# A change to a kernel

A Trainium2 kernel in Tile for eight cores. Each change is traced through the code before it is run; then its result is given, and at the end why.

## The inputs

From the reference program:

~~~python
D_MODEL = 1024
BATCH = 1
SEQ = 1024
DEPTH = 1
N_MIXERS = 2
FNET_GROUPS = 8
FNET_GROUP_DIM = D_MODEL // FNET_GROUPS
DIFF_HEADS = 8
DK = D_MODEL // (2 * DIFF_HEADS)
DV = 2 * DK
QK_WIDTH = DIFF_HEADS * 2 * DK
V_WIDTH = DIFF_HEADS * DV
Q_BLOCK = 128
ALIBI_MAX_BIAS = 8.0
D_FF = 2816
CONV_WIDTH = 3
LN_EPS = 1e-5
ALPHA = (2.0 * DEPTH) ** 0.25
BETA = (8.0 * DEPTH) ** -0.25
kernel_name = "hybrid_fnet_diffattn_encoder"
_drawn_inputs = setup_float32
def setup_float32(seed: int = 0) -> dict:
    key = jax.random.key(0)
    keys = iter(jax.random.split(key, 64))
    def nrm(shape, scale):
        return jax.random.normal(next(keys), shape, jnp.float32) * scale
    def gain(n):
        return 1.0 + nrm((n,), 0.02)
    d = {}
    d["x"] = nrm((BATCH, SEQ, D_MODEL), 1.0)
    d["c"] = nrm((BATCH, D_MODEL), 1.0)
    def ada(prefix):
        d[prefix + "ada_w"] = nrm((D_MODEL, 6 * D_MODEL), 0.5 * D_MODEL ** -0.5)
        d[prefix + "ada_b"] = nrm((6 * D_MODEL,), 0.01)
    def ln(name):
        d[name + "_g"] = gain(D_MODEL)
        d[name + "_b"] = nrm((D_MODEL,), 0.01)
    def ffn(prefix):
        d[prefix + "ffn_w_up"] = nrm((D_MODEL, 2 * D_FF), BETA * D_MODEL ** -0.5)
        d[prefix + "ffn_conv_w"] = nrm((CONV_WIDTH, 2 * D_FF), CONV_WIDTH ** -0.5)
        d[prefix + "ffn_conv_b"] = nrm((2 * D_FF,), 0.01)
        d[prefix + "ffn_w_down"] = nrm((D_FF, D_MODEL), BETA * D_FF ** -0.5)
    ada("l0_")
    d["l0_fnet_w_out"] = nrm((D_MODEL, D_MODEL), BETA * D_MODEL ** -0.5)
    ln("l0_ln_mix")
    ffn("l0_")
    ln("l0_ln_ffn")
    ada("l1_")
    w_qk = nrm((D_MODEL, 2 * QK_WIDTH), D_MODEL ** -0.5)
    w_v = nrm((D_MODEL, V_WIDTH), BETA * D_MODEL ** -0.5)
    d["l1_attn_w_in"] = jnp.concatenate([w_qk, w_v], axis=1)
    d["l1_attn_lambda_q1"] = nrm((DK,), 0.1)
    d["l1_attn_lambda_k1"] = nrm((DK,), 0.1)
    d["l1_attn_lambda_q2"] = nrm((DK,), 0.1)
    d["l1_attn_lambda_k2"] = nrm((DK,), 0.1)
    d["l1_attn_subln_g"] = gain(DV)
    d["l1_attn_w_out"] = nrm((V_WIDTH, D_MODEL), BETA * V_WIDTH ** -0.5)
    ln("l1_ln_mix")
    ffn("l1_")
    ln("l1_ln_ffn")
    return d
def setup_float32(seed=0):
    import zlib
    import numpy as np
    out = dict(_drawn_inputs(seed))
    spreads = {}
    factors = {'l0_ada_b': 8.0,
     'l0_ln_mix_g': 7.338,
     'l0_ln_mix_b': 14.852,
     'l0_ffn_conv_b': 64.0,
     'l0_ln_ffn_g': 8.004,
     'l0_ln_ffn_b': 16.336,
     'l0_ffn_w_up': 3.813,
     'l0_ffn_conv_w': 3.782,
     'l0_ffn_w_down': 3.751}
    for name, (base, spread) in spreads.items():
        noise = np.random.default_rng([zlib.crc32(name.encode()), seed]).standard_normal(out[name].shape)
        drawn = base * np.exp(spread * noise) if base else spread * noise
        out[name] = __import__('jax').numpy.asarray(drawn.astype(out[name].dtype))
    for name, factor in factors.items():
        out[name] = (out[name] * factor).astype(out[name].dtype)
    return out
def setup_inputs():
    return {k: jnp.asarray(v).astype(jnp.bfloat16) for k, v in setup_float32(0).items()}
~~~

## The kernel

This version passes the check below.

~~~python
import math
import numpy as np
import ml_dtypes
import concourse.bass as bass
from concourse import mybir
from concourse.libnrt import (
    TRN2_NUM_CORES_PER_NODE,
    PhysicalAddress,
    get_dma_mask_from_physical,
    logical_to_physical_core_id,
)
BF = mybir.dt.bfloat16
F32 = mybir.dt.float32
AF = mybir.ActivationFunctionType
OP = mybir.AluOpType
MESH = ("core_a", "core_b", "hbm")
G8 = [list(range(8))]
D = 1024
FF = 2816
FS = FF // 8
CH = [(0, 128), (128, 128)]
EPS = 1e-5
ALPHA = 2.0 ** 0.25
def input_shard_spec():
    return {"x": (None, MESH, None), "l0_ada_b": (None,)}
def _tables():
    s = np.arange(256)[:, None]
    m = np.arange(128)[None, :]
    ang = lambda k: 2 * np.pi * ((s * k) % 1024) / 1024
    blocks = []
    for r in (1, 3, 0, 2):
        c, sn = np.cos(ang(4 * m + r)), np.sin(ang(4 * m + r))
        if r == 0:
            sn[:, 0] = np.cos(ang(np.array([[512]])))[:, 0]
        blocks += [c, sn]
    seq = np.stack(blocks, axis=1).reshape(2, 128, 8, 128).transpose(1, 0, 2, 3)
    d = np.arange(128)
    a2 = 2 * np.pi * ((d[:, None] * d[None, :]) % 128) / 128
    norm = 1.0 / math.sqrt(1024 * 128)
    ch = np.concatenate([np.cos(a2) * norm, -np.sin(a2) * norm, np.sin(a2) * norm, np.eye(128)], axis=1)
    bf = ml_dtypes.bfloat16
    return np.ascontiguousarray(seq).astype(bf), ch.astype(bf)
def kernel(tc, ins, outs):
    nc = tc.nc
    seq_np, ch_np = _tables()
    seq_d = nc.inline_tensor(seq_np, name="dft_seq")
    ch_d = nc.inline_tensor(ch_np, name="dft_ch")
    NOSYNC = mybir.DependencyInfo(mybir.DependencyClass.NoSync, mybir.DependencyReason.DATA)
    SYNC = mybir.DependencyInfo(mybir.DependencyClass.Sync, mybir.DependencyReason.DATA)
    ET = mybir.EngineType
    with tc.sbuf_pool(name="sb", bufs=1) as p, tc.psum_pool(name="ps", bufs=1) as pp:
        T = lambda shape, dt, name, tag=None: p.tile(shape, dt, name=name, tag=tag or name)
        P = lambda shape, bank, name, dt=F32: pp.tile(shape, dt, name=name, tag=name, offset=bank * 2048)
        last = [None]
        after = [None]
        def load(out, in_):
            i = nc.sync.dma_start(out=out, in_=in_).ins
            if last[0] is not None:
                tc.add_manual_dep(i, last[0].name, NOSYNC, reason="load order")
            if after[0] is not None:
                tc.add_manual_dep(i, after[0].name, SYNC, reason="load start")
                after[0] = None
            last[0] = i
            return i
        hx = T([128, 8, 128], BF, "hx")
        fr = T([128, 8, 128], BF, "fr")
        ma = [T([128, 8, 3], F32, f"ma{i}") for i in range(2)]
        hall = [[T([128, 8, n, 64], BF, f"hall{a}{j}") for j, n in enumerate((2, 2, 4))] for a in range(2)]
        gr = [T([128, 8, 128], BF, f"gr{t}") for t in range(2)] + [T([128, 6, 128], BF, "gr2")]
        al = T([128, 4, 8, 256], BF, "al")
        def main(cc):
            sems = iter(cc.sems)
            def send(out, src, pattern, kind, **sizes):
                s = next(sems)
                inc = cc.remote_dma_broadcast_einops(out, src, remote_sem=s, **{kind: pattern}, sizes=sizes or None)
                return lambda: cc.wait_inc(s, inc, acquire=[out])
            A2A = ("R p S f -> S p R f", "rearrange")
            AG = ("R p f -> S p R f", "repeat")
            x = T([128, D], BF, "x")
            for h in range(2):
                nc.scalar.dma_start(out=x[:, h * 512:(h + 1) * 512], in_=ins["x"][0, :, h * 512:(h + 1) * 512])
            c8 = T([8, 128], BF, "c8")
            nc.scalar.dma_start(out=c8[:], in_=ins["c"][0].rearrange("(k p) -> k p", p=128))
            chm = T([128, 512], BF, "chm")
            nc.scalar.dma_start(out=chm[:], in_=ch_d[:, :])
            cd, ident = chm[:, 0:128], chm[:, 384:512]
            seq = T([128, 2, 8, 128], BF, "seq")
            eps_t = T([128, 2], F32, "eps_t")
            nc.vector.memset(eps_t[:, 0:1], EPS)
            nc.vector.memset(eps_t[:, 1:2], EPS / (ALPHA * ALPHA))
            warm = T([128, 2], F32, "warm")
            nc.scalar.activation(out=warm[:, 0:1], in_=eps_t[:, 0:1], func=AF.Sqrt)
            pid = nc.sync.partition_id()
            vpid = nc.vector.partition_id()
            ada = ins["l0_ada_w"].rearrange("(k p) n -> p k n", p=128)
            adb = ins["l0_ada_b"]
            aw = {}
            ab = [T([128, 3], BF, f"ab{i}") for i in range(2)]
            def load_ada(i, between=None):
                aw[i] = T([128, 8, 384], BF, f"aw{i}", tag="aw")
                for h in range(2):
                    if h and between:
                        load_gm(between)
                    load(aw[i][:, 4 * h:4 * h + 4], ada[:, 4 * h:4 * h + 4, bass.ds(pid * 384 + i * 3072, 384)])
                load(ab[i][:], adb[bass.ds(pid * 384 + i * 3072, 384)].rearrange("(q p) -> p q", p=128))
            load_ada(0)
            load(seq[:, :, 0:2], seq_d[:, :, 0:2])
            dz = T([128, 512], BF, "dz")
            nc.vector.memset(dz[:], 0.0)
            def spin(n, bank, rhs=None):
                if n == 0:
                    return
                t = P([128, 512], bank, f"spin{len(spins)}")
                spins.append(t)
                for _ in range(n):
                    nc.tensor.matmul(t[:], dz[:, 0:128], dz[:] if rhs is None else rhs, start=True, stop=True)
            spins = []
            spin(11, 7)
            st = T([128, 2, 6], F32, "st0")
            for h in range(2):
                nc.vector.bn_stats(out=st[:, h, :], in_=x[:, h * 512:(h + 1) * 512])
            mv0 = T([128, 2], F32, "mv0")
            rs0 = T([128, 1], F32, "rs0")
            nc.vector.bn_aggr(out=mv0[:], in_=st[:])
            nc.scalar.activation(out=rs0[:], in_=mv0[:, 1:2], func=AF.Sqrt, bias=eps_t[:, 0:1])
            nc.vector.reciprocal(out=rs0[:], in_=rs0[:])
            hn = T([128, D], BF, "hn")
            hn_i = nc.vector.tensor_scalar(out=hn[:], in0=x[:], scalar1=mv0[:, 0:1], scalar2=rs0[:], op0=OP.subtract, op1=OP.mult).ins
            wait_hx = send(hx[:], hn[:].rearrange("p (s f) -> p s f", s=8), *A2A)
            s8 = T([8, 128], BF, "s8")
            nc.scalar.activation(out=s8[:], in_=c8[:], func=AF.Silu)
            cps = P([128, 8], 6, "cps", BF)
            nc.tensor.transpose(cps[:], s8[:], chm[0:8, 384:392])
            cs = T([128, 8], BF, "cs")
            nc.scalar.copy(out=cs[:], in_=cps[:])
            nc.scalar.activation(out=warm[:, 0:1], in_=eps_t[:, 0:1], func=AF.Sqrt)
            rotf = T([128, 256], F32, "rotf")
            nc.scalar.copy(out=rotf[:, 0:128], in_=ident)
            nc.scalar.copy(out=rotf[:, 128:256], in_=ident)
            rot = lambda lanes: rotf[:, lanes:lanes + 128]
            after[0] = hn_i
            load(seq[:, :, 2:4], seq_d[:, :, 2:4])
            load(seq[:, :, 4:8], seq_d[:, :, 4:8])
            wo = T([128, 8, D], BF, "wo")
            wod = ins["l0_fnet_w_out"].rearrange("(g p) n -> p g n", p=128)
            def load_wo(*parts):
                for g, h0, *h1 in parts:
                    c = slice(512 * h0, 512 * (h1[0] if h1 else h0 + 1))
                    load(wo[:, g, c], wod[:, g, c])
            load_wo((0, 0, 2), (1, 0))
            def ada_matmuls(i, bank):
                mps = P([128, 3], bank, f"mps{i}")
                for q in range(3):
                    for k in range(8):
                        nc.tensor.matmul(mps[:, q:q + 1], aw[i][:, k, q * 128:(q + 1) * 128], cs[:, k:k + 1], start=(k == 0), stop=(k == 7))
                return mps
            def ada_vectors(i, mps):
                mo = T([128, 3], F32, f"mo{i}")
                mo_i = nc.vector.tensor_tensor(out=mo[:], in0=mps[:], in1=ab[i][:], op=OP.add).ins
                return ma[i][:].rearrange("p r q -> p (r q)"), send(ma[i][:], mo[:], *AG), mo_i
            mps = ada_matmuls(0, 7)
            spin(2, 6)
            wait_hx()
            he = T([128, 4, 128], BF, "he")
            ho = T([128, 4, 128], BF, "ho")
            nb = T([128, 2, 128], BF, "nb")
            hee = T([128, 2, 128], BF, "hee")
            heo = T([128, 2, 128], BF, "heo")
            nc.vector.tensor_tensor(out=ho[:], in0=hx[:, 0:4], in1=hx[:, 4:8], op=OP.subtract)
            nc.vector.tensor_tensor(out=nb[:], in0=hx[:, 6:8], in1=hx[:, 2:4], op=OP.subtract)
            ma1, wait_ma1, mo_i = ada_vectors(0, mps)
            after[0] = mo_i
            load_wo((1, 1), (2, 0, 2), (3, 0, 2), (4, 0, 2), (5, 0))
            nc.vector.tensor_tensor(out=he[:], in0=hx[:, 0:4], in1=hx[:, 4:8], op=OP.add)
            nc.vector.tensor_tensor(out=hee[:], in0=he[:, 0:2], in1=he[:, 2:4], op=OP.add)
            nc.vector.tensor_tensor(out=heo[:], in0=he[:, 0:2], in1=he[:, 2:4], op=OP.subtract)
            a_, b_ = ho[:, 0:2], ho[:, 2:4]
            Pt = T([128, 514], BF, "Pt")
            Qt = T([128, 514], BF, "Qt")
            nc.gpsimd.memset(Qt[:, 0:514:512], 0.0)
            C1, S1, C3, S3, C0, S0, C2, S2 = range(8)
            plans = [
                ("po", 0, [[(a_, C1), (nb, S1)], [(a_, C3), (b_, S3)]]),
                ("qo", 1, [[(a_, S1), (b_, C1)], [(a_, S3), (nb, C3)]]),
                ("ee", 2, [[(hee, C0)], [(hee, S0)]]),
                ("eo", 3, [[(heo, C2)], [(heo, S2)]]),
            ]
            sc1 = T([128, 1], F32, "sc1")
            shv = T([128, 1], BF, "shv")
            chs = T([128, 384], BF, "chs")
            for nm, bank, groups in plans:
                ps = P([128, 2, 128], bank, nm)
                for q, terms in enumerate(groups):
                    mm = [(src, tb, i) for src, tb in terms for i in range(2)]
                    for n, (src, tb, i) in enumerate(mm):
                        nc.tensor.matmul(ps[:, q, :], src[:, i, :], seq[:, i, tb, :], start=(n == 0), stop=(n == len(mm) - 1))
                t4 = lambda t: t[:, 0:512].rearrange("p (m q) -> p q m", q=4)
                if nm == "po":
                    nc.scalar.copy(out=t4(Pt)[:, 1::2, :], in_=ps[:])
                elif nm == "qo":
                    nc.vector.tensor_copy(out=t4(Qt)[:, 1::2, :], in_=ps[:])
                elif nm == "ee":
                    nc.vector.tensor_copy(out=Pt[:, 0:512:4], in_=ps[:, 0, :])
                    nc.vector.tensor_copy(out=Pt[:, 512:513], in_=ps[:, 1, 0:1])
                    nc.vector.tensor_copy(out=Qt[:, 4:512:4], in_=ps[:, 1, 1:128])
                else:
                    nc.scalar.copy(out=Pt[:, 2:512:4], in_=ps[:, 0, :])
                    nc.scalar.copy(out=Qt[:, 2:512:4], in_=ps[:, 1, :])
            wait_ma1()
            nc.vector.tensor_scalar(out=sc1[:], in0=ma1[:, bass.ds(vpid + 8, 1)], scalar1=1.0, scalar2=None, op0=OP.add)
            nc.vector.tensor_scalar(out=shv[:], in0=ma1[:, bass.ds(vpid, 1)], scalar1=1024.0, scalar2=None, op0=OP.mult)
            nc.vector.tensor_scalar(out=chs[:], in0=chm[:, 0:384], scalar1=sc1[:], scalar2=None, op0=OP.mult)
            fT = T([128, D], BF, "fT")
            fq = [P([128, 256], bank, f"fq{j}") for j, bank in enumerate((4, 6, 5, 7))]
            cols = (slice(0, 256), slice(256, 512), slice(512, 256, -1), slice(256, 0, -1))
            for j, sl in enumerate(cols):
                nc.tensor.matmul(fq[j][:], chs[:, 0:128], Pt[:, sl], start=True, stop=False)
                if j == 0:
                    nc.tensor.matmul(fq[0][:, 0:1], cd, shv[:], start=False, stop=False)
            for j, sl in enumerate(cols):
                nc.tensor.matmul(fq[j][:], chs[:, 128:256] if j < 2 else chs[:, 256:384], Qt[:, sl], start=False, stop=True)
            for j in range(4):
                o = fT[:, 256 * j:256 * j + 256]
                if j % 2:
                    nc.scalar.copy(out=o, in_=fq[j][:])
                else:
                    ft_i = nc.vector.tensor_copy(out=o, in_=fq[j][:]).ins
            wait_fr = send(fr[:], fT[:].rearrange("p (s f) -> p s f", s=8), *A2A)
            def gate_columns(i, col):
                gc = T([128, 8], BF, f"gc{i}")
                nc.vector.tensor_scalar(out=gc[:], in0=col, scalar1=1.0 / ALPHA, scalar2=None, op0=OP.mult)
                return gc
            def gate_rows(i, gc, bank, parts):
                w, l = D // parts, 128 // parts
                ps = P([128, w], bank, f"gps{i}")
                for c in range(w // 128):
                    for h in range(parts):
                        k = h * (w // 128) + c
                        nc.tensor.matmul(ps[h * l:(h + 1) * l, c * 128:(c + 1) * 128], gc[:, k:k + 1].to_broadcast([128, l]), ident, start=True, stop=True)
                return ps
            gps = gate_rows(0, gate_columns(0, ma1[:, 16:24]), 6, 2)
            g1b = T([128, 512], BF, "g1b")
            nc.scalar.copy(out=g1b[:], in_=gps[:])
            spin(5, 0)
            xh = T([128, 2, 512], BF, "xh")
            gm = {nm: T([128, w], BF, nm) for nm, w in (("mix_g", 512), ("mix_b", 512), ("ffn_g", 256), ("ffn_b", 256))}
            def load_gm(nm):
                w = gm[nm].shape[1]
                l = w // 8
                load(gm[nm][:], ins["l0_ln_" + nm].rearrange("(h w) -> h w", w=w)[:, None, :].to_broadcast([D // w, l, w]))
            after[0] = ft_i
            load_wo((5, 1), (6, 0, 2), (7, 0, 2))
            for h in range(2):
                load(xh[h * 64:h * 64 + 64], ins["x"][0].rearrange("(a q) d -> q a d", q=64)[:, :, h * 512:(h + 1) * 512])
            load_ada(1, "mix_g")
            load_gm("mix_b")
            wu = T([128, 8, 2, FS], BF, "wu")
            wud = ins["l0_ffn_w_up"].rearrange("(k p) (h n) -> p k h n", p=128, h=2)
            KO = [0, 4, 1, 5, 2, 6, 3, 7]
            def load_wu(ks):
                for k in ks:
                    load(wu[:, k], wud[:, k, :, bass.ds(pid * FS, FS)])
            load_wu(KO[:4])
            same = T([128, 128], F32, "same")
            lane = T([128, 4, 6], F32, "lane")
            nc.vector.tensor_tensor(out=same[:], in0=rot(0), in1=rot(32), op=OP.add)
            nc.vector.tensor_tensor(out=same[:], in0=same[:], in1=rot(64), op=OP.add)
            nc.vector.tensor_tensor(out=same[:], in0=same[:], in1=rot(96), op=OP.add)
            nc.vector.memset(lane[:], 0.0)
            for j in range(4):
                nc.vector.memset(lane[32 * j:32 * j + 32, j, :], 1.0)
            wait_fr()
            yp = [P([128, 512], 4 + a, f"yp{a}") for a in range(2)]
            for a, gs in ((0, range(7)), (1, range(2)), (0, (7,)), (1, range(2, 8))):
                for g in gs:
                    for h in range(2):
                        nc.tensor.matmul(yp[a][h * 64:h * 64 + 64, :], fr[:, g, a * 64:a * 64 + 64], wo[:, g, h * 512:(h + 1) * 512], start=(g == 0), stop=(g == 7))
            ma2 = None
            sc2 = T([128, 8], F32, "sc2")
            cwf = T([128, 7, 4], F32, "cwf")
            h2 = [T([128, 8, 64], BF, f"h2{a}") for a in range(2)]
            x1 = [T([128, 512], BF, f"x1{a}") for a in range(2)]
            wait_h = [[None] * 3, [None] * 3]
            h2_i = [None, None]
            def front(a):
                bank = (6, 5)[a]
                tile = lambda nm, w=512, dt=BF: T([128, w], dt, f"{nm}a{a}")
                y, z, m, xn = (tile("res_" + c) for c in "yzmn")
                def means(nm, src, which):
                    s6, mv, rs = (tile(nm + c, w, F32) for c, w in (("s6", 6), ("mv", 2), ("rs", 1)))
                    sp = P([128, 2, 6], bank, f"{nm}sp{a}")
                    nc.vector.bn_stats(out=s6[:], in_=src)
                    yield
                    for h in range(2):
                        nc.tensor.matmul(sp[:, h, :], rot(64 * h), s6[:], start=True, stop=True)
                    yield
                    nc.vector.bn_aggr(out=mv[:], in_=sp[:])
                    nc.scalar.activation(out=rs[:], in_=mv[:, 1:2], func=AF.Sqrt, bias=eps_t[:, which:which + 1])
                    yield mv[:, 0:1], rs[:]
                if a:
                    yc = tile("res_c")
                    nc.scalar.copy(out=yc[:], in_=yp[a][:])
                    yield "c"
                    nc.vector.tensor_tensor(out=y[:], in0=yc[:], in1=g1b[:], op=OP.mult)
                else:
                    nc.vector.tensor_tensor(out=y[:], in0=yp[a][:], in1=g1b[:], op=OP.mult)
                yield "y"
                nc.vector.tensor_tensor(out=z[:], in0=y[:], in1=xh[:, a, :], op=OP.add)
                yield "z"
                for l, mr in zip("bsa", means("mz", z[:], 1)):
                    yield l
                mu, rs = mr
                nc.vector.scalar_tensor_tensor(out=m[:], in0=z[:], scalar=mu, in1=gm["mix_g"][:], op0=OP.subtract, op1=OP.mult)
                yield "m"
                nc.vector.reciprocal(out=rs, in_=rs)
                yield "r"
                nc.vector.scalar_tensor_tensor(out=x1[a][:], in0=m[:], scalar=rs, in1=gm["mix_b"][:], op0=OP.mult, op1=OP.add)
                yield "x"
                for l, mr in zip("BSA", means("mx", x1[a][:], 0)):
                    yield l
                mu, rs = mr
                nc.vector.reciprocal(out=rs, in_=rs)
                nc.vector.tensor_scalar(out=xn[:], in0=x1[a][:], scalar1=mu, scalar2=rs, op0=OP.subtract, op1=OP.mult)
                yield "N"
                tp = [P([128, 2, 128], (7, 3 + 2 * a)[e], f"tp{a}{e}", BF) for e in range(2)]
                for c in range(4):
                    nc.tensor.transpose(tp[c % 2][:, c // 2, :], xn[:, c * 128:(c + 1) * 128], ident)
                yield "T"
                for c in range(4):
                    for h in range(2):
                        k = c + 4 * h
                        src, dst = tp[c % 2][:, c // 2, h * 64:h * 64 + 64], h2[a][:, 2 * c + h, :]
                        if c % 2:
                            i = nc.scalar.activation(out=dst, in_=src, func=AF.Identity, scale=sc2[:, k:k + 1], bias=ma2[:, k:k + 1])
                        else:
                            i = nc.vector.tensor_scalar(out=dst, in0=src, scalar1=sc2[:, k:k + 1], scalar2=ma2[:, k:k + 1], op0=OP.mult, op1=OP.add)
                h2_i[a] = i.ins
                for j, (c, n) in enumerate(((0, 2), (2, 2), (4, 4))):
                    wait_h[a][j] = send(hall[a][j][:].rearrange("p r c q -> p r (c q)"), h2[a][:, c:c + n].rearrange("p c q -> p (c q)"), *AG)
                yield "H"
            def h_rows(a, k):
                c, h = k % 4, k // 4
                return hall[a][min(c, 2)][:, :, h + (2 if c == 3 else 0), :]
            us = {}
            x1p = [P([128, 2, 256], bank, f"x1p{a}") for a, bank in ((0, 6), (1, 4))]
            def quarter_rows(a):
                for b in range(2):
                    for j in range(4):
                        lane0 = 64 * (j // 2) + 32 * b
                        nc.tensor.matmul(x1p[a][32 * j:32 * j + 32, b, :], ident[:, lane0:lane0 + 32], x1[a][:, (j % 2) * 256:(j % 2) * 256 + 256], start=True, stop=True)
            def conv_columns():
                cwp = P([128, 7, 4], 1, "cwp", BF)
                for hf in range(2):
                    for c in range(2):
                        nc.tensor.transpose(cwp[:, hf * 3 + c, :], cv[:, hf, c * 128:c * 128 + 128], chm[0:4, 384:388])
                    for b in range(2):
                        nc.tensor.transpose(cwp[64 * b:64 * b + 64, hf * 3 + 2, :], cv[:, hf, 256:320], chm[0:4, 384:388])
                        l = 64 * (1 - hf) + 32 * b
                        nc.tensor.transpose(cwp[l:l + 32, 6, :], cv[:, hf, 320:352], chm[0:4, 384:388])
                return cwp
            edge = [T([128, 2, 10], BF, f"edge{i}") for i in range(3)]
            for e in edge:
                nc.vector.memset(e[:], 0.0)
            BLOCKS = {(0, 1): [(0, 8, 0)], (0, 0): [(0, 8, 2)], (1, 1): [(0, 4, 0), (4, 4, 1)], (1, 0): [(0, 4, 2), (4, 2, 3), (6, 2, 7)]}
            def open_up(t):
                for hf in (1, 0):
                    us[t, hf] = [P([128, n, 2, 64], bank, f"u{t}{hf}{r}") for r, n, bank in BLOCKS[t, hf]]
            def up(t, hf, part, r0, n, a, k):
                o = CH[t][0]
                b0 = r0 - BLOCKS[t, hf][part][0]
                nc.tensor.matmul(us[t, hf][part][:, b0:b0 + n, a, :], wu[:, k, hf, o:o + 128], h_rows(a, k)[:, r0:r0 + n], start=(a == 0 and k == 0), stop=(a == 1 and k == 7))
            FIRST = [(k, hf) for k in KO for hf in (1, 0)]
            def up_first(steps):
                for k, hf in steps:
                    for h in range(2):
                        up(0, hf, 0, 4 * h, 4, 0, k)
            ups = 0
            fronts = [front(0), front(1)]
            cv = T([4, 2, FS], BF, "cv")
            for word in ("0yzb 1c 1y 0s spin3 0am ada1 0r 0x mo1 0B spin4 1z 0S spin5 0A 0N 1b 0T mod2 0H 1s 1a gate2 spin5 1mrx 1B copies 1S up up up 1A 1N 1T up up up 1H up up up quarters").split():
                if word == "ada1":
                    mps = ada_matmuls(1, 1)
                elif word == "mo1":
                    ma2, wait_ma2, mo1_i = ada_vectors(1, mps)
                    after[0] = mo1_i
                    load(cv[0:3], ins["l0_ffn_conv_w"].rearrange("w (h f) -> w h f", h=2)[:, :, bass.ds(pid * FS, FS)])
                    load(cv[3:4], ins["l0_ffn_conv_b"][None, :].rearrange("w (h f) -> w h f", h=2)[:, :, bass.ds(pid * FS, FS)])
                    load_wu(KO[4:])
                elif word == "mod2":
                    wait_ma2()
                    nc.vector.tensor_scalar(out=sc2[:], in0=ma2[:, 8:16], scalar1=1.0, scalar2=None, op0=OP.add)
                    gc2 = gate_columns(1, ma2[:, 16:24])
                elif word == "gate2":
                    gps = gate_rows(1, gc2, 2, 4)
                    cwp = conv_columns()
                    quarter_rows(0)
                elif word == "copies":
                    g2b = T([128, 256], BF, "g2b")
                    nc.scalar.copy(out=g2b[:], in_=gps[:])
                    nc.scalar.copy(out=cwf[:], in_=cwp[:])
                elif word == "quarters":
                    quarter_rows(1)
                elif word == "up":
                    if not us:
                        open_up(0)
                        wait_h[0][0]()
                    elif ups in (4, 8):
                        wait_h[0][ups // 4]()
                    up_first(FIRST[ups:ups + 1])
                    ups += 1
                elif word[:4] == "spin":
                    spin(int(word[4:]), 0)
                else:
                    for l in word[1:]:
                        assert next(fronts[int(word[0])]) == l
            tc.keep_in_program_order(nc.gpsimd.memset(al[:], 0.0))
            nc.scalar.activation(out=warm[:, 1:2], in_=eps_t[:, 0:1], func=AF.Gelu)
            after[0] = h2_i[1]
            wd = T([128, 2, 8, D], BF, "wd")
            wd2 = T([128, 6, D], BF, "wd2")
            wds = ins["l0_ffn_w_down"].rearrange("(r f) n -> f r n", r=8)
            for t, (o, n) in enumerate(CH[:2]):
                for r in range(0, 8, 2):
                    load(wd[:, t, r:r + 2], wds[o:o + n, r:r + 2])
            wdr = ins["l0_ffn_w_down"].rearrange("(r g f) n -> r f g n", r=8, f=16)
            for r in range(8):
                load(wd2[16 * r:16 * r + 16], wdr[r][:, 16:22])
            load_gm("ffn_g")
            load_gm("ffn_b")
            x1q = T([128, 2, 2, 256], BF, "x1q")
            wait_g = {}
            up_first(FIRST[ups:])
            for hf in (1, 0):
                for j, ks in enumerate((KO[:2], KO[2:4], KO[4:])):
                    if hf:
                        wait_h[1][j]()
                    for k in ks:
                        for h in range(2):
                            up(0, hf, 0, 4 * h, 4, 1, k)
            for a in range(2):
                nc.vector.tensor_copy(out=x1q[:, a], in_=x1p[a][:])
            A2A_G = "R (i f) S q -> S (R f) i q", "rearrange"
            f_, v_, gl_, ga_ = {}, {}, {}, {}
            def conv(t, hf):
                us_ = [u[:].rearrange("p r a q -> p (r a q)") for u in us[t, hf]]
                ff = T([128, D], F32, f"f{t}{hf}", tag=f"f{hf}" if t == 0 else f"f1{hf}")
                vv = v_[t, hf] = T([128, D], BF, f"v{t}{hf}", tag=f"v{t}{hf}")
                w = lambda i: cwf[:, hf * 3 + t, i:i + 1]
                def stt(out, u, i, add):
                    nc.vector.scalar_tensor_tensor(out=out, in0=u, scalar=w(i), in1=add, op0=OP.mult, op1=OP.add)
                c0 = 0
                for h, u in enumerate(us_):
                    m = u.shape[1]
                    c1 = c0 + m
                    nc.scalar.activation(out=ff[:, c0:c1], in_=u, func=AF.Identity, scale=w(1), bias=w(3))
                    yield
                    stt(ff[:, c0 + 1:c1], u[:, 0:m - 1], 0, ff[:, c0 + 1:c1])
                    if h:
                        before = us_[h - 1]
                        stt(ff[:, c0:c0 + 1], before[:, before.shape[1] - 1:], 0, ff[:, c0:c0 + 1])
                        stt(vv[:, c0 - 1:c0], u[:, 0:1], 2, ff[:, c0 - 1:c0])
                    stt(vv[:, c0:c1 - 1], u[:, 1:m], 2, ff[:, c0:c1 - 1])
                    c0 = c1
                    yield
                nc.vector.tensor_copy(out=vv[:, D - 1:D], in_=ff[:, D - 1:D])
                yield
            half = lambda nm, tag, dt=BF: T([128, D], dt, nm, tag=tag)[:, 0:512].rearrange("p (r q) -> p r q", q=64)
            ALL = slice(0, 8)
            uz, uy1, uy0 = (P([128, 8, 64], 4 + i, "u" + nm) for i, nm in enumerate(("z", "y1", "y0")))
            es = P([128, 3, 2, 8], 7, "es")
            def up_rest(u, hf, a, l, o, n, k):
                nc.tensor.matmul(u[l:l + n], wu[:, k, hf, o:o + n], h_rows(a, k), start=(k == 0), stop=(k == 7))
            def edge_conv(x, u, ci, swap, nm, f, vtag):
                w = lambda i: cwf[:, ci, i:i + 1]
                e = edge[x]
                ef = e[:].rearrange("p a b -> p (a b)")
                nc.scalar.copy(out=e[:, :, 0:8], in_=u[:, :, 0:64:63].rearrange("p r q -> p q r"))
                nc.scalar.activation(out=f, in_=u[:], func=AF.Identity, scale=w(1), bias=w(3))
                yield
                for l in range(0, 128, swap):
                    a = (l // swap) % 2
                    src = l + swap - 2 * swap * a
                    mv = ef[:, a:a + 18].rearrange("p (x y) -> p x y", y=9)[:, :, 0:8]
                    nc.tensor.matmul(es[l:l + swap, x], ident[:, src:src + swap], mv, start=True, stop=True)
                yield
                v = half("v" + nm, vtag)
                stt = lambda out, u, i, add: nc.vector.scalar_tensor_tensor(out=out, in0=u, scalar=w(i), in1=add, op0=OP.mult, op1=OP.add)
                stt(f[:, :, 1:64], u[:, :, 0:63], 0, f[:, :, 1:64])
                yield v
                stt(f[:, :, 0], es[:, x, 1], 0, f[:, :, 0])
                stt(v[:, :, 0:63], u[:, :, 1:64], 2, f[:, :, 0:63])
                stt(v[:, :, 63], es[:, x, 0], 2, f[:, :, 63])
                yield
            for hf in (1, 0):
                for _ in conv(0, hf):
                    pass
            for k in KO:
                for hf in range(2):
                    for a in range(2):
                        up_rest(uz, hf, a, 64 * (1 - hf) + 32 * a, 320, 32, k)
            for u, hf in ((uy1, 1), (uy0, 0)):
                for k in KO:
                    for a in range(2):
                        up_rest(u, hf, a, 64 * a, 256, 64, k)
            fzy = T([128, D], F32, "fzy0", tag="f1")[:].rearrange("p (x r q) -> p x r q", x=2, q=64)
            cz = edge_conv(0, uz, 6, 32, "z", fzy[:, 0], "v11")
            cy1 = edge_conv(1, uy1, 5, 64, "y1", half("fy1", "f0", F32), "v10")
            cy0 = edge_conv(2, uy0, 2, 64, "y0", fzy[:, 1], "v01")
            next(cz)
            gl0 = T([128, D], BF, "glu0", tag="gl0")
            ga0 = T([128, D], BF, "ga0")
            nc.scalar.activation(out=gl0[:], in_=v_[0, 1][:], func=AF.Gelu)
            nc.gpsimd.tensor_tensor(out=ga0[:], in0=gl0[:], in1=v_[0, 0][:], op=OP.mult)
            wait_g[0] = send(gr[0][:], ga0[:].rearrange("p (s f) -> p s f", s=8), *A2A)
            open_up(1)
            def up_one(hf, part, ks):
                r0, n, _ = BLOCKS[1, hf][part]
                for k in ks:
                    for a in range(2):
                        up(1, hf, part, r0, n, a, k)
            up_one(1, 0, KO[:4])
            next(cy1)
            next(cy0)
            for c in (cz, cy1, cy0):
                next(c)
            up_one(1, 0, KO[4:])
            up_one(1, 1, KO)
            for part in range(3):
                up_one(0, part, KO)
            vz, vy1, vy0 = (next(c) for c in (cz, cy1, cy0))
            glz, gly = half("glz", "gl1"), half("gly", "gl0")
            next(cz)
            nc.scalar.activation(out=glz[64:128], in_=vz[0:64], func=AF.Gelu)
            next(cy1)
            next(cy0)
            c11 = conv(1, 1)
            next(c11)
            nc.scalar.activation(out=gly, in_=vy1, func=AF.Gelu)
            gaz = T([128, 8, 64], BF, "gaz")
            gay = T([128, 8, 64], BF, "gay")
            nc.gpsimd.tensor_tensor(out=gaz[64:128], in0=glz[64:128], in1=vz[64:128], op=OP.mult)
            nc.gpsimd.tensor_tensor(out=gay[:], in0=gly, in1=vy0, op=OP.mult)
            wait_z = [send(gr[2][:, 4:6, 64 * a:64 * a + 64], gaz[64 + 32 * a:96 + 32 * a], *A2A_G, f=16) for a in range(2)]
            wait_z += [send(gr[2][:, 0:4, 64 * a:64 * a + 64], gay[64 * a:64 * a + 64], *A2A_G, f=16) for a in range(2)]
            wait_g[2] = lambda: [w() for w in wait_z]
            c10 = conv(1, 0)
            next(c11)
            next(c11)
            next(c10)
            for _ in c11:
                pass
            gl1 = T([128, D], BF, "glu1", tag="gl1")
            ga1 = T([128, D], BF, "ga1")
            next(c10)
            next(c10)
            nc.scalar.activation(out=gl1[:], in_=v_[1, 1][:], func=AF.Gelu)
            nc.gpsimd.tensor_tensor(out=ga1[:, 0:510], in0=gl1[:, 0:510], in1=v_[1, 0][:, 0:510], op=OP.mult)
            next(c10)
            next(c10)
            nc.vector.tensor_tensor(out=ga1[:, 510:766], in0=gl1[:, 510:766], in1=v_[1, 0][:, 510:766], op=OP.mult)
            next(c10)
            next(c10)
            nc.vector.tensor_tensor(out=ga1[:, 766:D], in0=gl1[:, 766:D], in1=v_[1, 0][:, 766:D], op=OP.mult)
            wait_g[1] = send(gr[1][:], ga1[:].rearrange("p (s f) -> p s f", s=8), *A2A)
            nc.scalar.activation(out=warm[:, 0:1], in_=eps_t[:, 0:1], func=AF.Sqrt)
            y2 = [P([128, 256], 4 + i, f"y2{i}") for i in range(4)]
            def down(i, t):
                for r in range(8 if t < 2 else 6):
                    w = wd[:, t, r] if t < 2 else wd2[:, r]
                    for j in range(4):
                        nc.tensor.matmul(y2[i][32 * j:32 * j + 32, :], gr[t][:, r, 32 * i:32 * i + 32], w[:, 256 * j:256 * j + 256], start=(t == 0 and r == 0), stop=(t == 1 and r == 7))
            fin = T([128, 4, 256], BF, "fin")
            def back_chain(i):
                t = f"b{i}"
                y, z, m = (T([128, 256], BF, f"res_{c}b{i}") for c in "yzm")
                s6, s24 = T([128, 6], F32, "s6" + t), T([128, 4, 6], F32, "s24" + t)
                sp = P([128, 4, 6], i, "sp" + t)
                mv, rs = T([128, 2], F32, "mv" + t), T([128, 1], F32, "rs" + t)
                flat = lambda x: x[:].rearrange("p a b -> p (a b)")
                nc.vector.tensor_tensor(out=y[:], in0=y2[i][:], in1=g2b[:], op=OP.mult)
                yield
                nc.vector.tensor_tensor(out=z[:], in0=y[:], in1=x1q[:, i // 2, i % 2], op=OP.add)
                yield
                nc.vector.bn_stats(out=s6[:], in_=z[:])
                yield
                nc.vector.tensor_tensor(out=s24[:], in0=s6[:, None, :].to_broadcast([128, 4, 6]), in1=lane[:], op=OP.mult)
                yield
                nc.tensor.matmul(flat(sp), same[:], flat(s24), start=True, stop=True)
                yield
                nc.vector.bn_aggr(out=mv[:], in_=sp[:])
                nc.scalar.activation(out=rs[:], in_=mv[:, 1:2], func=AF.Sqrt, bias=eps_t[:, 1:2])
                yield
                nc.vector.scalar_tensor_tensor(out=m[:], in0=z[:], scalar=mv[:, 0:1], in1=gm["ffn_g"][:], op0=OP.subtract, op1=OP.mult)
                yield
                nc.vector.reciprocal(out=rs[:], in_=rs[:])
                yield
                nc.vector.scalar_tensor_tensor(out=fin[:, i], in0=m[:], scalar=rs[:], in1=gm["ffn_b"][:], op0=OP.mult, op1=OP.add)
                yield
            back = [back_chain(i) for i in range(4)]
            wait_g[0]()
            wait_g[2]()
            for i in range(2):
                down(i, 0)
                down(i, 2)
            down(2, 0)
            wait_g[1]()
            for piece in ((0, 1), (1, 1), (2, 2), "00000", (2, 1), "1101011", (3, 0), (3, 2), (3, 1), "002121121223232323323333"):
                if isinstance(piece, tuple):
                    down(*piece)
                else:
                    for i in piece:
                        next(back[int(i)], None)
            return fin
        shared = [hx, fr, *ma, *hall[0], *hall[1], *gr]
        with tc.manual_schedule(engines={ET.PE, ET.DVE, ET.Activation}):
            with tc.collective(replica_groups=G8, shared_outs=[s[:] for s in shared], sems=16) as cc:
                fin = main(cc)
        NODE = TRN2_NUM_CORES_PER_NODE
        with tc.collective(replica_groups=G8, shared_outs=[al[:]], sems=4) as cc:
            for i in range(4):
                for arm in tc.SwitchCoreId([ET.Pool], n=4 * NODE):
                    rank = arm.logical % 8
                    base = arm.logical % NODE - rank
                    phys = [logical_to_physical_core_id(base + r, arm.node_id_4, trn_type="TRN2") for r in range(8)]
                    assert phys[rank] == arm.pa.phys
                    mask = [get_dma_mask_from_physical(q, phys[0]) for q in phys]
                    pa = PhysicalAddress.from_phys(phys[0])
                    cc.remote_dma(al[:, i, rank, :], fin[:, i, :], remote_sem=cc.sems[i], pid=pa.pnc, routing_id=pa.rid, dma_engine_mask=mask[rank])
                    if not rank:
                        cc.wait_inc(cc.sems[i], sum(bin(m).count("1") for m in mask), acquire=[al[:, i]])
        ov = outs[0][0].rearrange("(r i q) (j c) -> i j q r c", i=4, q=32, j=4)
        for i in range(4):
            for j in range(4):
                lanes = slice(32 * j, 32 * j + 32)
                nc.sync.dma_start(out=ov[i][j], in_=al[lanes, i])
~~~

## The check

Each version is built for the chip and then run in the instruction-level simulator with its race detector on. The run must end, and the outputs must be finite and agree with the reference within bounds. A version can fail by a data race, a semaphore race, a deadlock, NaN or inf, wrong values, a read of memory that it has not written, or a refusal by the build. The simulator fills memory that was never written with NaN and refuses most reads of bytes that still belong to an earlier tile. Tile gives a tile its slot at its first write; tiles of one tag take their slots in the order in which the code first writes them, while other ready work may be reordered; a deadlock over slots is found when the kernel is built.

## Change 1, to the kernel above

~~~diff
--- before.py
+++ after.py
@@ -152,11 +152,16 @@
                 mps = P([128, 3], bank, f"mps{i}")
                 for q in range(3):
                     for k in range(8):
-                        nc.tensor.matmul(mps[:, q:q + 1], aw[i][:, k, q * 128:(q + 1) * 128], cs[:, k:k + 1], start=(k == 0), stop=(k == 7))
+                        nc.tensor.matmul(mps[:, q:q + 1], aw[i][:, k, q * 128:(q + 1) * 128], cs[:, k:k + 1], start=(k == 0), stop=(i == 0 and k == 7))
+                    if i:
+                        nc.tensor.matmul(mps[:, q:q + 1], ident, ab[i][:, q:q + 1], start=False, stop=True)
                 return mps
             def ada_vectors(i, mps):
                 mo = T([128, 3], F32, f"mo{i}")
-                mo_i = nc.vector.tensor_tensor(out=mo[:], in0=mps[:], in1=ab[i][:], op=OP.add).ins
+                if i:
+                    mo_i = nc.scalar.copy(out=mo[:], in_=mps[:]).ins
+                else:
+                    mo_i = nc.vector.tensor_tensor(out=mo[:], in0=mps[:], in1=ab[i][:], op=OP.add).ins
                 return ma[i][:].rearrange("p r q -> p (r q)"), send(ma[i][:], mo[:], *AG), mo_i
             mps = ada_matmuls(0, 7)
             spin(2, 6)
@@ -252,6 +257,9 @@
             load_wo((5, 1), (6, 0, 2), (7, 0, 2))
             for h in range(2):
                 load(xh[h * 64:h * 64 + 64], ins["x"][0].rearrange("(a q) d -> q a d", q=64)[:, :, h * 512:(h + 1) * 512])
+            cv = T([4, 2, FS], BF, "cv")
+            load(cv[0:3], ins["l0_ffn_conv_w"].rearrange("w (h f) -> w h f", h=2)[:, :, bass.ds(pid * FS, FS)])
+            load(cv[3:4], ins["l0_ffn_conv_b"][None, :].rearrange("w (h f) -> w h f", h=2)[:, :, bass.ds(pid * FS, FS)])
             load_ada(1, "mix_g")
             load_gm("mix_b")
             wu = T([128, 8, 2, FS], BF, "wu")
@@ -305,7 +313,7 @@
                 else:
                     nc.vector.tensor_tensor(out=y[:], in0=yp[a][:], in1=g1b[:], op=OP.mult)
                 yield "y"
-                nc.vector.tensor_tensor(out=z[:], in0=y[:], in1=xh[:, a, :], op=OP.add)
+                (nc.gpsimd if a else nc.vector).tensor_tensor(out=z[:], in0=y[:], in1=xh[:, a, :], op=OP.add)
                 yield "z"
                 for l, mr in zip("bsa", means("mz", z[:], 1)):
                     yield l
@@ -349,7 +357,7 @@
                         lane0 = 64 * (j // 2) + 32 * b
                         nc.tensor.matmul(x1p[a][32 * j:32 * j + 32, b, :], ident[:, lane0:lane0 + 32], x1[a][:, (j % 2) * 256:(j % 2) * 256 + 256], start=True, stop=True)
             def conv_columns():
-                cwp = P([128, 7, 4], 1, "cwp", BF)
+                cwp = P([128, 7, 4], 4, "cwp", BF)
                 for hf in range(2):
                     for c in range(2):
                         nc.tensor.transpose(cwp[:, hf * 3 + c, :], cv[:, hf, c * 128:c * 128 + 128], chm[0:4, 384:388])
@@ -376,30 +384,27 @@
                         up(0, hf, 0, 4 * h, 4, 0, k)
             ups = 0
             fronts = [front(0), front(1)]
-            cv = T([4, 2, FS], BF, "cv")
-            for word in ("0yzb 1c 1y 0s spin3 0am ada1 0r 0x mo1 0B spin4 1z 0S spin5 0A 0N 1b 0T mod2 0H 1s 1a gate2 spin5 1mrx 1B copies 1S up up up 1A 1N 1T up up up 1H up up up quarters").split():
+            for word in ("0yzb 1c 1y 0s spin3 1z 0am ada1 mo1 0r 0x 0B spin4 0S 1b 1s spin2 0A 1a 0N 1m 0T mod2 0H gate2 copies 1r 1x 1B spin5 up up 1S up up up 1A 1N up up 1T 1H quarters").split():
                 if word == "ada1":
                     mps = ada_matmuls(1, 1)
                 elif word == "mo1":
                     ma2, wait_ma2, mo1_i = ada_vectors(1, mps)
                     after[0] = mo1_i
-                    load(cv[0:3], ins["l0_ffn_conv_w"].rearrange("w (h f) -> w h f", h=2)[:, :, bass.ds(pid * FS, FS)])
-                    load(cv[3:4], ins["l0_ffn_conv_b"][None, :].rearrange("w (h f) -> w h f", h=2)[:, :, bass.ds(pid * FS, FS)])
                     load_wu(KO[4:])
                 elif word == "mod2":
                     wait_ma2()
                     nc.vector.tensor_scalar(out=sc2[:], in0=ma2[:, 8:16], scalar1=1.0, scalar2=None, op0=OP.add)
                     gc2 = gate_columns(1, ma2[:, 16:24])
                 elif word == "gate2":
-                    gps = gate_rows(1, gc2, 2, 4)
+                    gps = gate_rows(1, gc2, 6, 4)
                     cwp = conv_columns()
-                    quarter_rows(0)
                 elif word == "copies":
                     g2b = T([128, 256], BF, "g2b")
                     nc.scalar.copy(out=g2b[:], in_=gps[:])
                     nc.scalar.copy(out=cwf[:], in_=cwp[:])
                 elif word == "quarters":
                     quarter_rows(1)
+                    quarter_rows(0)
                 elif word == "up":
                     if not us:
                         open_up(0)
@@ -429,7 +434,9 @@
             load_gm("ffn_b")
             x1q = T([128, 2, 2, 256], BF, "x1q")
             wait_g = {}
-            up_first(FIRST[ups:])
+            up_first(FIRST[ups:8])
+            wait_h[0][2]()
+            up_first(FIRST[8:])
             for hf in (1, 0):
                 for j, ks in enumerate((KO[:2], KO[2:4], KO[4:])):
                     if hf:
~~~

### Trace

1. The hunks, in diff order.
   - `ada_matmuls` / `ada_vectors`: for i=1 one identity matmul per column q adds `ab[1]` in PSUM tile `mps1` (bank 1), and `mo1` is written by `nc.scalar.copy`.
   - Loads: `cv` and its two DMAs move ahead of `load_ada(1, "mix_g")`.
   - `front`: for a=1, `z` is computed on `nc.gpsimd`.
   - `cwp` moves from bank 1 to bank 4.
   - Loop: a new word list, `gps1` from bank 2 to bank 6, and `quarter_rows(0)` moved into `quarters` after `quarter_rows(1)`.
   - Tail: `up_first(FIRST[ups:])` is split at index 8, with `wait_h[0][2]()` between.

2. Bias matmul. Does the new accumulation group give 8 products plus the bias? For q=0: k=0 has start=True, k=1..7 accumulate, none stops since `i == 0 and k == 7` is False; then `ident.T @ ab[1][:, 0:1]` with start=False, stop=True adds the bias column. `ident` is `chm[:, 384:512]`, [128,128] BF, and the moving operand is [128,1] BF. Output is [128,1] F32. q=1 then begins with start=True, which by the Trainium skill (PSUM page) clears bits over the whole bank but no data; q=0's group is already complete, so nothing more accumulates there. q=2 is the same. For i=0 the stop stays at k=7 and the vector add remains. The values match the former sum.

3. Who writes `ab[1]` before the PE reads it? The last `load` in `load_ada(1, "mix_g")` writes all [128,3], and that call precedes the loop. `aw1` shares the tag `aw` with `aw0`, whose last reader is `ada_matmuls(0, 7)`, long before. ACT may read PSUM and writes F32 `mo1` in SBUF. `mo1_i` is now an ACT instruction used as a SYNC dependency for a load; `h2_i[1]`, also the result of an ACT instruction, is used for the same purpose. Closed.

4. Load chain. After the move, the order is wo parts, two xh, cv[0:3], cv[3:4], aw1 half 0, mix_g, aw1 half 1, ab1, mix_b, wu for k=0,4,1,5. `after[0] = ft_i` is consumed by the first wo load. In `mo1`, `after[0]` is consumed by the first of `load_wu(KO[4:])`. Can that block something mo1 needs? mo1 needs aw1, ab1 and cs, and ACT work before it (0a's Sqrt), which needs xh and wo; all of these are issued earlier. No cycle. `cv` has four rows: three from conv_w and one from conv_b, both written before `conv_columns`.

5. Generator labels. Front 0 from the words: y z b, s, a m, r, x, B, S, A, N, T, H. Front 1: c, y, z, b, s, a, m, r, x, B, S, A, N, T, H. Both match the yields, so no assert fires. `ma2` is set by `mo1` before `mod2`, which precedes `0H`; `gc2` is set before `gate2`; `cwp` and `gps` are set before `copies`.

6. Semaphores. Order of sends: hx, ma0, fr, ma1, three for h0, three for h1, g0, four for z, g1: 16 out of 16, same order as formerly. Each has its own semaphore, so no wait can be met by a different increment.

7. Up steps. The list holds 2+3+2 = 7 `up`, so `ups` runs 0..6: wait_h[0][0] at 0, wait_h[0][1] at 4, and the third never inside the loop. FIRST[0..3] uses k=0,4 (hall j=0), FIRST[4..7] uses k=1,5 (j=1), FIRST[8..15] uses k=2,6,3,7 (j=2). Tail: FIRST[7:8] is k=5 hf 0, covered by the wait at 4; then wait_h[0][2], then FIRST[8:]. Is any hall read ahead of its wait? No. The sixteen steps all run once.

8. Bank 6. `gps0` is read into `g1b` before the fronts. `mzsp0` is written at 0s and read at 0a; `mxsp0` at 0S and 0A; `gps1` at gate2, after 0A; it is read at `copies`; `x1p0` is written at `quarters`, later. Had `quarter_rows(0)` stayed in gate2, it would have met `gps1` live in bank 6; the move avoids that. Each earlier tile's last reader precedes the next tile's first write in the fixed order.

9. Bank 4. `yp0` is last read at 0y by DVE; `cwp` is written at gate2, read at copies; `x1p1` is written at quarters; it is read into `x1q` before `uz` is first written by `up_rest`. Bank 5: `yp1` read at 1c, `mzsp1` written at 1s and read at 1a, `mxsp1` at 1S and 1A, `tp11` at 1T, read at 1H, then `uy1`. Closed.

10. Banks 0 to 3 and 7. `us[0,1]` is 1024 F32 per partition, 4096 bytes, banks 0 and 1; `us[0,0]` banks 2 and 3. Before the first `up`: the spins end with spin5, `mps1` was read at mo1, `tp01` (bank 3) at 0H. All precede it. Bank 7: `tp00` is read at 0H, `tp10` written at 1T, `es` later.

11. Gpsimd add. `y` and `xh` are SBUF BF tiles, output BF in SBUF, no PSUM operand, so the rule that GpSimd cannot touch PSUM holds: `yp1` reaches it only through `yc` and `y`. Tile supplies the semaphores for these cross-engine edges.

12. Could Pool, outside `manual_schedule`, cause a hang? z1 needs only y1, which DVE issues before 0a. The ma1 send needs PE and ACT work independent of z1. DVE reaches 0H only after 1b, hence after z1, so sends of h2 come after z1 in any consistent order. Even if a wait for ma2 stood ahead of z1, its senders need nothing from z1. No cycle.

13. PE cross-core waits: `up` waits on hall[0][0], sent at 0H on every core, before the PE words that follow. wu for k=0,4,1,5 was loaded independently of mo1; k=2,6,3,7 need mo1 only, long past. `quarter_rows` reads `x1[0]` and `x1[1]`, written at 0x and 1x and never overwritten.

14. Weighing. No fault emerged. The riskiest new access is the reuse of bank 6 by `gps1` and then `x1p0`, closed by `nc.scalar.copy(out=g2b[:], in_=gps[:])` standing before `quarters`; next is the split at FIRST[8:], closed by `wait_h[0][2]()`. Residual doubt is the Pool ordering that Tile chooses. A pass is forecast.

Verdict before the run: it passes the check (chance of passing: 87 in 100).

### Result

The version passed the check.

## Why change 1 passed

A near version failed with a data race:

~~~text
concourse.bass_interp.WorkerRaceCondition: Worker process crashed during simulation: 1 (exit code 1), 2 (exit code 1), 3 (exit code 1), 4 (exit code 1), 5 (exit code 1), 6 (exit code 1), 7 (exit code 1)
Worker 1 raised bass_rust.RaceCondition: Multi-core race on hall02_106: prior op issued by core 0, current op issued by core 0 (detected on core 0)
READ(hall02_106) without proper synchronization with prior op WRITE(hall02_106) that updates collective_6_88 to 2, but this READ only waited on collective_6_88 >= 0.
[cut]
~~~

From that version to this one:

~~~diff
--- before.py
+++ after.py
@@ -435,5 +435,7 @@
             x1q = T([128, 2, 2, 256], BF, "x1q")
             wait_g = {}
-            up_first(FIRST[ups:])
+            up_first(FIRST[ups:8])
+            wait_h[0][2]()
+            up_first(FIRST[8:])
             for hf in (1, 0):
                 for j, ks in enumerate((KO[:2], KO[2:4], KO[4:])):
~~~

The place that could most easily have broken is the third wait for row half 0. `wait_h[0][2]` was called only from the `up` word, under `elif ups in (4, 8)`. The old list held nine `up` words, so the ninth arrived with `ups` at 8 and made the call. The new list holds 2+3+2 = 7, so `ups` runs from 0 to 6: the first `up` calls `wait_h[0][0]` under `if not us`, and of the two waits under the `elif` only `wait_h[0][1]` is called.

`FIRST[8:]` uses k = 2, 6, 3, 7, and `h_rows` gives `min(c, 2)` = 2 for all of them, which is `hall[0][2]`, the tile named `hall02`. The added `wait_h[0][2]()` between `FIRST[ups:8]` and `FIRST[8:]` restores the call.

The near version lacks exactly that line, and its message names a READ of `hall02_106` that waited on `collective_6_88 >= 0` against a WRITE that raised it to 2. That READ is likely the k = 2 matmul. The rule, agreeing with the message, is that `wait_inc` orders the later accesses of the buffers in `acquire=`. With no call, nothing holds the read until the pushes land (eight senders adding 2 each, 16).

The bank moves close by list order: `gps1` is read at `copies` before `quarters` writes `x1p0`, and `cwp` likewise before `x1p1`.

The trace in hindsight. The forecast was right. Step 7 decided it: it counted seven `up` words, saw that the third wait is "never inside the loop", and closed the reads with the added call. One statement is too narrow: step 12 says that z1 needs only y1, but the add also reads `xh`, as step 11 says; the `xh` loads wait on nothing that z1 produces, so the conclusion of step 12 stands. Step 14 put the bank 6 reuse above this wait; the near version's run shows a failure for the wait, and none is shown for bank 6. Step 14's open doubt, the Pool ordering that Tile chooses, rested on an unseen builder decision; in the simulator the result settles it for this build, as it does the deadlock question of step 12. Whether the order holds on a chip was not run.

To carry over. When a schedule list that triggers waits by a step counter is shortened, recount its words against every threshold, and check that each buffer's `wait_inc` is still called before the first read of that buffer.
